# A change to a kernel

A Trainium2 kernel in raw Bass for eight cores. Each change is traced through the code before it is run; then its result is given, and at the end why.

## The inputs

From the reference program:

~~~python
D_MODEL = 1024
BATCH = 16
SEQ = 4096
DEPTH = 1
DEC_BATCH = 8
DEC_SEQ = 16
PAST_LEN = 4096
N_ATT_HEADS = 8
HEAD_DIM = 64
ATT_DIM = N_ATT_HEADS * HEAD_DIM
N_CONV_GROUPS = 8
CONV_DIM = N_CONV_GROUPS * HEAD_DIM
CONV_WIDTH = 3
D_FF = 4 * D_MODEL
Q_BLOCK = 128
NORM_EPS = 1e-6
PROJ_DIM = 3 * ATT_DIM + N_ATT_HEADS + 3 * CONV_DIM
ATT_SCALE = HEAD_DIM ** -0.5
def setup_inputs(seed: int = 0) -> dict:
    key = jax.random.key(seed)
    ks = jax.random.split(key, 24)
    def nrm(k, shape, scale=1.0):
        return jax.random.normal(k, shape, jnp.float32) * scale
    return {
        'x_prompt': nrm(ks[0], (BATCH, SEQ, D_MODEL)),
        'x_sample': nrm(ks[1], (DEC_BATCH, DEC_SEQ, D_MODEL)),
        'cache_k': nrm(ks[2], (DEPTH, DEC_BATCH, PAST_LEN, N_ATT_HEADS, HEAD_DIM)),
        'cache_v': nrm(ks[3], (DEPTH, DEC_BATCH, PAST_LEN, N_ATT_HEADS, HEAD_DIM)),
        'cache_logf': jax.nn.log_sigmoid(3.0 + nrm(ks[4], (DEPTH, DEC_BATCH, PAST_LEN, N_ATT_HEADS))),
        'cache_conv': nrm(ks[5], (DEPTH, DEC_BATCH, CONV_WIDTH - 1, CONV_DIM), 0.5),
        'c_prompt': nrm(ks[6], (BATCH, D_MODEL)),
        'c_sample': nrm(ks[7], (DEC_BATCH, D_MODEL)),
        'w_ada': nrm(ks[8], (DEPTH, D_MODEL, 6 * D_MODEL), 0.2 * D_MODEL ** -0.5),
        'b_ada': nrm(ks[9], (DEPTH, 6 * D_MODEL), 0.01),
        'g_norm1': 1.0 + nrm(ks[10], (DEPTH, D_MODEL), 0.05),
        'g_norm2': 1.0 + nrm(ks[11], (DEPTH, D_MODEL), 0.05),
        'w_in': nrm(ks[12], (DEPTH, D_MODEL, PROJ_DIM), D_MODEL ** -0.5),
        'b_f': 3.0 + nrm(ks[13], (DEPTH, N_ATT_HEADS), 0.5),
        'w_conv': nrm(ks[14], (DEPTH, CONV_WIDTH, CONV_DIM), CONV_WIDTH ** -0.5),
        'g_attn_out': 1.0 + nrm(ks[15], (DEPTH, ATT_DIM), 0.05),
        'g_conv_out': 1.0 + nrm(ks[16], (DEPTH, CONV_DIM), 0.05),
        'w_out': nrm(ks[17], (DEPTH, D_MODEL, D_MODEL), D_MODEL ** -0.5),
        'w_up': nrm(ks[18], (DEPTH, D_MODEL, D_FF), D_MODEL ** -0.5),
        'w_down': nrm(ks[19], (DEPTH, D_FF, D_MODEL), D_FF ** -0.5),
        'w_ada_final': nrm(ks[20], (D_MODEL, 2 * D_MODEL), 0.2 * D_MODEL ** -0.5),
        'b_ada_final': nrm(ks[21], (2 * D_MODEL,), 0.01),
        'g_final': 1.0 + nrm(ks[22], (D_MODEL,), 0.05),
    }
~~~

## The kernel

This version passes the check below. Parts that the changes do not touch are left out, as marked.

~~~python
import contextlib
import numpy as np
import concourse.bass as bass
import concourse.mybir as mybir
from concourse.bass_utils import run_bass_kernel_spmd
F32 = mybir.dt.float32
BF16 = mybir.dt.bfloat16
AF = mybir.ActivationFunctionType
ALU = mybir.AluOpType
D = 1024
NH = 8
HD = 64
ATT = 512
CONV = 512
DFF = 4096
PROJ = 3080
EPS = 1e-6
ATT_SCALE = HD ** -0.5
NCORES = 8
GW = 512
LOOK = 3
PAIR_FILL = 14
OFF_FILL = 9
class Group:
    def __init__(self, idx, si, g, ntok, hist, first, last):
        self.idx, self.si, self.g = idx, si, g
        self.W = min(GW, ntok - g * GW)
        self.ntl = (self.W + 127) // 128
        self.TW = min(128, self.W)
        self.t0 = g * GW
        self.j0 = hist + self.t0 // 128
        self.nk = self.j0 + self.ntl
        self.first, self.last = first, last
        self.sample = hist > 0
        self.steps = [(hl, j) for hl in range(4) for j in range(self.nk)]
# ... lines 36 to 72 left out
class Plan:
    def __init__(self, groups, PT):
        self.groups = groups
        self.bank, self.ordinal, self.before = {}, {}, {}
        self.count = [0] * 8
# ... lines 78 to 82 left out
        NG = len(groups)
        n = ntri = noff = nfac = 0
        for G in groups:
            i = G.idx
            self.step0[i], self.tri0[i], self.off0[i], self.fac0[i] = n, ntri, noff, nfac
# ... lines 88 to 96 left out
        for it in range(-1, NG + 1):
            A = groups[it] if 0 <= it < NG else None
            B = groups[it - 1] if it >= 1 else None
            C = groups[it + 1] if it + 1 < NG else None
# ... lines 101 to 167 left out
    def use(self, key, bank=None, counted=True):
        if bank is None:
            bank = self.ring % 4
            self.ring += 1
        self.bank[key], self.ordinal[key] = bank, self.count[bank]
        self.before[key] = self.latest[bank]
        self.latest[bank] = key
        if counted:
            self.count[bank] += 1
    def block(self, key, last_use):
        self.block_of[key] = len(self.blocks)
        self.blocks.append((key, last_use))
def build_program(cfg):
    S = cfg["S"]
    NSEQ = cfg["NSEQ"]
    PAST = cfg["P"]
    T = cfg["T"]
    PT = PAST // 128
    nc = bass.Bass("TRN2", target_bir_lowering=False)
    def din(name, shape, dt=F32):
        return nc.dram_tensor(name, list(shape), dt, kind="ExternalInput").ap()
    def dout(name, shape, dt=F32):
        return nc.dram_tensor(name, list(shape), dt, kind="ExternalOutput").ap()
    def dscr(name, shape, dt):
        return nc.dram_tensor(name, list(shape), dt, kind="Internal").ap()
# ... lines 193 to 228 left out
    wdn_b = dscr("wdn_b", [DFF, D], BF16)
    groups = []
    def add_groups(s_):
        for g in range(S // GW):
            groups.append(Group(len(groups), s_, g, S, 0, g == 0, g == S // GW - 1))
    add_groups(0)
    groups.append(Group(len(groups), 2, 0, T, PT, True, True))
    for s_ in range(1, NSEQ):
        add_groups(s_)
    NG = len(groups)
    plan = Plan(groups, PT)
    c0_ = 3 * ATT + NH
    in_col = {"q": 0, "k": ATT, "v": 2 * ATT, "b": c0_, "c": c0_ + CONV, "u": c0_ + 2 * CONV}
    def group(it):
        return groups[it] if 0 <= it < NG else None
    def x_rows(G):
        return xs if G.sample else xp[G.si]
    def out_rows(G):
        return (ys, ks, vs, lfs, convs) if G.sample else (yp[G.si], kp[G.si], vp[G.si], lfp[G.si], convp[G.si])
    stack = contextlib.ExitStack()
    def sbuf(name, shape, dt):
        return stack.enter_context(nc.sbuf_tensor(name, list(shape), dt))
    def view(t, off, shape, dt):
        es = 2 if dt == BF16 else 4
        n = int(np.prod(shape[1:]))
        ap = t[:, off // 4:(off + n * es) // 4]
        if dt != F32:
            ap = ap.bitcast(dt)
        if len(shape) == 3:
            ap = ap.rearrange("p (a b) -> p a b", b=shape[2])
        elif len(shape) == 4:
            ap = ap.rearrange("p (a b c) -> p a b c", b=shape[2], c=shape[3])
        return ap
# ... lines 262 to 325 left out
    psum = stack.enter_context(nc.psum_tensor("ps", [128, 8, 512], F32))
    EPSC, SSP, LNP, RSP, SSF, LNF, RSF, SSN, LNN, RSN, STL, STR = 0, 4, 8, 12, 16, 20, 24, 28, 32, 36, 40, 48
    def sem(name):
        return stack.enter_context(nc.semaphore(name))
# ... lines 330 to 335 left out
    d_w = [sem("wring_in%d" % i) for i in range(3)]
    s_silu, s_ce, s_modr, s_mc, s_modc = sem("silu"), sem("c_exp"), sem("modr"), sem("modcol"), sem("modc_made")
    s_arow, d_modd, d_gt1, d_wo, s_fold, d_wob = (sem("A_row"), sem("mod_rows_out"), sem("gt1_in"), sem("wout_in"),
                                                  sem("wout_scaled"), sem("wout_out"))
# ... lines 340 to 362 left out
    s_lcj, s_lc, s_ckT = sem("cache_F_step"), sem("cache_F"), sem("ckT_made")
    ntl0 = [int(v) for v in np.cumsum([0] + [G.ntl for G in groups])]
    tiles_before = [[sum(G.ntl > tl for G in groups[:i]) for tl in range(4)] for i in range(NG + 1)]
    def freed(key):
        k = key[0]
# ... lines 368 to 382 left out
        if k == "v":
            return s_v, ntl0[i] + key[2] + 1
        if k == "S" or k == "SA":
            return s_P, plan.step0[i] + key[2] + 1
        if k == "O":
# ... lines 388 to 392 left out
        if k == "dn":
            return s_dn, 2 * ntl0[i] + key[2] * groups[i].ntl + key[3] + 1
        if k == "st":
            return s_sl, i + 1
        if k == "tp":
            return (s_hPD, s_hPA)[key[2] % 2], 4 * i + 2 * (key[2] // 2) + 2
        if k == "tn":
            return (s_hND, s_hNA)[key[2] % 2], 4 * i + 2 * (key[2] // 2) + 2
        if k == "ot" or k == "ob":
            return s_o, 2 * (2 * ntl0[i] + key[2] * groups[i].ntl + key[3]) + (1 if k == "ot" else 2)
        if k == "u":
            return s_u, 4 * i + key[2] + 1
# ... lines 405 to 413 left out
    def bank(key):
        return psum[:, plan.bank[key], :]
    def claim(e, key):
        old = plan.before[key]
        if old is not None:
            e.wait_ge(*freed(old))
    def written(e, key):
        e.wait_ge(full[plan.bank[key]], plan.ordinal[key] + 1)
    def filled(ins, key):
        ins.then_inc(full[plan.bank[key]], 1)
    def block_in(e, key):
        n = plan.block_of[key]
        if n < 16:
            e.wait_ge(d_wa[n % 3], 16 * (n // 3 + 1))
        else:
            e.wait_ge(d_w[n % 3], 16 * ((n - 16) // 3 + 1))
        return n % 3
    def step_out(e, a):
        G = next(G for G in reversed(groups) if plan.step0[G.idx] <= a)
        i = G.idx
        hl, j = G.steps[a - plan.step0[i]]
        has_off = 1 if G.j0 else 0
        if j == G.nk - 1:
            e.wait_ge(s_pair, 4 * i + hl + 1)
        elif j == G.j0 - 1:
            e.wait_ge(s_off, plan.off0[i] + hl + 1)
        else:
            e.wait_ge(s_back, plan.step0[i] - 4 * i - plan.off0[i] + hl * (G.nk - 1 - has_off) + j + 1 - (has_off if j >= G.j0 else 0))
    def heads_made(i, cc):
        return 4 * sum(not G.sample for G in groups[:i]) + cc + 1
    def pe_program(e):
        def mm(out, lhsT, rhs, start, stop):
            return e.matmul(out, lhsT=lhsT, rhs=rhs, start=start, stop=stop, skip_group_check=True)
        def scores(A, s):
            hl, j = A.steps[s]
            c0 = max(0, j - A.j0) * 128
            TWk = A.TW if j == A.nk - 1 else 128
            ka, kb = ("SA", A.idx, s), ("S", A.idx, s)
            claim(e, ka)
            claim(e, kb)
            mm(bank(ka)[0:TWk, c0:A.W], kT[0:64, hl, j * 128:j * 128 + TWk], qT[0:64, hl, c0:A.W], True, True)
            filled(mm(bank(kb)[0:TWk, c0:A.W], kT[64:128, hl, j * 128:j * 128 + TWk], qT[64:128, hl, c0:A.W], True, True), kb)
        def values(A, s):
# ... lines 457 to 472 left out
            O, L = bank(("O", i, hl)), bank(("L", i, hl))
# ... lines 474 to 516 left out
        def h_transposes(name, G, b):
            key = (name, G.idx, b)
            claim(e, key)
            out = bank(key).bitcast(BF16)
            for cc in range(2):
                for tl in range(G.ntl):
                    ins = e.transpose(out[:, cc * 512 + tl * 128:cc * 512 + tl * 128 + G.TW],
                                      h0[0:G.TW, tl, (2 * b + cc) * 128:(2 * b + cc + 1) * 128], identB[0:G.TW, 0:G.TW])
            filled(ins, key)
        def projection(name, G, s):
            for p in range(4):
                key = (name, G.idx, p)
                claim(e, key)
                for c in range(8):
                    ins = mm(bank(key)[:, 0:G.W], wring[:, s, c, p * 128:(p + 1) * 128], hT[:, c, 0:G.W], c == 0, c == 7)
                filled(ins, key)
        def projection_tile(name, G, s, tl):
            key = (name, G.idx, tl)
            claim(e, key)
            for c in range(8):
                ins = mm(bank(key)[0:G.TW, :], hT[:, c, tl * 128:tl * 128 + G.TW], wring[:, s, c, :], c == 0, c == 7)
            filled(ins, key)
# ... lines 539 to 555 left out
        for it in range(-1, NG + 1):
            A, B, C = group(it), group(it - 1), group(it + 1)
# ... lines 558 to 603 left out
                    e.wait_ge(d_lfc, 16)
                    lf1 = lfc.rearrange("p t h -> p (t h)")
                    claim(e, ("cF",))
                    filled(mm(bank(("cF",))[:, 0:PT * NH], triF[:, :], lf1, True, True), ("cF",))
                    claim(e, ("cG",))
                    filled(mm(bank(("cG",))[:, 0:PT * NH], onesF[:, :], lf1, True, True), ("cG",))
                    for j in range(PT):
                        key = ("ck", j)
                        claim(e, key)
                        e.wait_ge(d_ck[j % 4], 16 * (j // 4 + 1))
                        for p in range(4):
                            ins = e.transpose(bank(key)[:, p * 128:(p + 1) * 128], kst[:, j % 4, p * 128:(p + 1) * 128],
                                              identF[:, :])
                        filled(ins, key)
                key = ("fl", i)
                claim(e, key)
                if i == 0:
                    e.wait_ge(d_wfl, 16)
                e.wait_ge(s_hPD, 4 * i + 4)
                e.wait_ge(s_hPA, 4 * i + 4)
                for tl in range(ntl):
                    for c in range(8):
                        ins = mm(bank(key)[0:TW, tl * NH:(tl + 1) * NH], hT[:, c, tl * 128:tl * 128 + TW], wflb[:, c, :],
                                 c == 0, c == 7)
                filled(ins, key)
                projection("q", C, block_in(e, ("q", i)))
                key = ("cum", i)
                claim(e, key)
                e.wait_ge(s_lf, i + 1)
                lf2 = lfst[:, 0:ntl, :].rearrange("p t h -> p (t h)")
                mm(bank(key)[:, 0:ntl * NH], triF[:, :], lf2, True, True)
                filled(mm(bank(key)[:, 64:64 + ntl * NH], onesF[:, :], lf2, True, True), key)
                projection("u", C, block_in(e, ("u", i)))
                projection("c", C, block_in(e, ("c", i)))
                s = block_in(e, ("k", i))
                for tl in range(ntl):
                    projection_tile("k", C, s, tl)
                s = block_in(e, ("v", i))
                for tl in range(ntl):
                    projection_tile("v", C, s, tl)
                    key = ("kt", i, tl)
                    claim(e, key)
                    e.wait_ge(s_k, ntl0[i] + tl + 1)
                    for p in range(4):
                        ins = e.transpose(bank(key)[:, p * 128:p * 128 + TW], kst[0:TW, tl, p * 128:(p + 1) * 128],
                                          identF[0:TW, 0:TW])
                    filled(ins, key)
            if A is not None:
                TW = A.TW
                e.wait_ge(s_att, 4 * it + 4)
                e.wait_ge(s_z, 4 * it + 4)
                for half in range(2):
                    s = block_in(e, ("o", it, half))
                    for tl in range(A.ntl):
                        for w, key in enumerate((("ot", it, half, tl), ("ob", it, half, tl))):
                            claim(e, key)
                            for c in range(4):
                                ins = mm(bank(key)[0:TW, :], mT[:, 4 * w + c, tl * 128:tl * 128 + TW], wring[:, s, 4 * w + c, :],
                                         c == 0, c == 3)
                            filled(ins, key)
            if C is not None:
                projection("b", C, block_in(e, ("b", C.idx)))
    def act_program(e):
        def ssq(src, G, tl, ss, ln, rs, n, s_sq, s_ln, s_rs):
            TW = G.TW
            e.activation(h0[0:TW, tl, :], src, AF.Square, accum_out=small[0:TW, ss + tl:ss + tl + 1]).then_inc(s_sq, 1)
            e.wait_ge(s_sq, ntl0[G.idx] + tl + 1)
            e.activation(small[0:TW, ln + tl:ln + tl + 1], small[0:TW, ss + tl:ss + tl + 1], AF.Ln, bias=small[0:TW, 0:1],
                         scale=1.0 / n).then_inc(s_ln, 1)
            e.wait_ge(s_ln, ntl0[G.idx] + tl + 1)
            e.activation(small[0:TW, rs + tl:rs + tl + 1], small[0:TW, ln + tl:ln + tl + 1], AF.Exp, scale=-0.5).then_inc(s_rs, 1)
        def modulated(name, G, b, sc, sh, s_h):
            key = (name, G.idx, b)
            written(e, key)
            for cc in range(2):
                c = 2 * b + cc
                e.activation(hT[:, c, 0:G.W], bank(key).bitcast(BF16)[:, cc * 512:cc * 512 + G.W], AF.Identity,
                             bias=modc[:, G.si, sh, c:c + 1], scale=modc[:, G.si, sc, c:c + 1]).then_inc(s_h, 1)
        e.dma_start(out=wo32, in_=w_out.rearrange("(c p) n -> p c n", p=128)).then_inc(d_wo, 16)
        e.wait_ge(d_col, 16 * 13)
        e.activation(ctmp[:, :, :], cT[:, :, :], AF.Exp, scale=-1.0).then_inc(s_ce, 1)
        e.wait_ge(s_eps, 1)
        e.wait_ge(s_modc, 12)
        for it in range(-1, NG + 1):
            A, B, C = group(it), group(it - 1), group(it + 1)
            for kind, s in plan.order[it] if it >= 0 else ():
                if kind == "tn" and s % 2 == 1:
                    modulated("tn", B, s, 2, 3, s_hNA)
                elif kind == "qk":
                    hl, j = A.steps[s]
                    W = A.W
                    a = plan.step0[it] + s
                    c0 = max(0, j - A.j0) * 128
                    TWk = A.TW if j == A.nk - 1 else 128
                    if a >= 4:
                        step_out(e, a - 4)
                    written(e, ("S", it, s))
                    b = plan.bank["SA", it, s]
                    e.activation(Pr[0:TWk, a % 4, :, c0:W], psum[0:TWk, b:b + 2, c0:W], AF.Exp,
                                 scale=ATT_SCALE).then_inc(s_P, 1)
                elif kind == "pv" and A.steps[s][1] == A.nk - 1:
                    hl, W = A.steps[s][0], A.W
                    e.wait_ge(s_pair, 4 * it + hl + 1)
                    if hl > 0:
                        e.wait_ge(s_att, 4 * it + hl)
                    e.activation(rec[:, 0:W], bank(("L", it, hl))[:, 0:W], AF.Ln).then_inc(s_ll, 1)
                    e.wait_ge(s_ll, 4 * it + hl + 1)
                    e.activation(rec[:, 0:W], rec[:, 0:W], AF.Exp, scale=-1.0).then_inc(s_rec, 1)
            if A is not None:
                written(e, ("st", it))
                TW = A.TW
                def by_tile(t, c):
                    return t[0:TW, c:c + 8].rearrange("p (a b) -> p a b", b=4)[:, :, 0:A.ntl]
                e.activation(by_tile(small, STL), by_tile(bank(("st", it)), 0), AF.Ln, bias=small[0:TW, 0:1],
                             scale=1.0 / ATT).then_inc(s_sl, 1)
                e.wait_ge(s_sl, it + 1)
                e.activation(by_tile(small, STR), by_tile(small, STL), AF.Exp, scale=-0.5).then_inc(s_sr, 1)
            if C is not None:
                for tl in range(C.ntl):
                    n = ntl0[C.idx] + tl
                    e.wait_ge(d_xp[n % 2], 16 * (n // 2 + 1))
                    ssq(xin[0:C.TW, n % 2, :], C, tl, SSP, LNP, RSP, D, s_sqP, s_lnP, s_rsP)
                for b in (1, 3):
                    modulated("tp", C, b, 0, 1, s_hPA)
                i, TW, ntl = C.idx, C.TW, C.ntl
                k_dst, v_dst, lf_dst = out_rows(C)[1:4]
                e.wait_ge(s_flx, i + 1)
                e.activation(flx[0:TW, 0:ntl, :], flx[0:TW, 0:ntl, :], AF.Exp, scale=-1.0).then_inc(s_fle, 1)
                e.wait_ge(s_fle, i + 1)
                e.activation(flx[0:TW, 0:ntl, :], flx[0:TW, 0:ntl, :], AF.Ln, bias=1.0).then_inc(s_fll, 1)
            for p in range(4):
                if C is not None:
                    written(e, ("q", C.idx, p))
                    e.copy(qT[:, p, 0:C.W], bank(("q", C.idx, p))[:, 0:C.W]).then_inc(s_q, 1)
                if B is not None and p < B.ntl:
                    e.wait_ge(s_x2, 2 * ntl0[it - 1] + B.ntl + p + 1)
                    ssq(xres[0:B.TW, p, :], B, p, SSF, LNF, RSF, D, s_sqF, s_lnF, s_rsF)
            if C is not None:
                n0 = ntl0[i]
                if i == 0:
                    e.wait_ge(d_modd, 16)
                for cc in range(4):
                    written(e, ("u", i, cc))
                    e.copy(cu[:, cc, 2:2 + C.W], bank(("u", i, cc))[:, 0:C.W]).then_inc(s_u, 1)
                for tl in range(ntl):
                    written(e, ("k", i, tl))
                    e.copy(kst[0:TW, tl, :], bank(("k", i, tl))[0:TW, :]).then_inc(s_k, 1)
                    e.wait_ge(s_k, n0 + tl + 1)
                    e.dma_start(out=k_dst[C.t0 + tl * 128:C.t0 + tl * 128 + TW, :], in_=kst[0:TW, tl, :]).then_inc(d_k, 16)
                for tl in range(ntl):
                    written(e, ("v", i, tl))
                    e.copy(vst[0:TW, tl, :], bank(("v", i, tl))[0:TW, :]).then_inc(s_v, 1)
                    e.wait_ge(s_v, n0 + tl + 1)
                    e.dma_start(out=v_dst[C.t0 + tl * 128:C.t0 + tl * 128 + TW, :], in_=vst[0:TW, tl, :]).then_inc(d_v, 16)
                e.wait_ge(s_lf, i + 1)
                for tl in range(ntl):
                    e.dma_start(out=lf_dst[C.t0 + tl * 128:C.t0 + tl * 128 + TW, :], in_=lfst[0:TW, tl, :]).then_inc(d_lf, 16)
                e.wait_ge(s_kd, n0 + ntl)
                if C.j0 > 0:
                    e.wait_ge(s_ko, plan.off0[i] // 4 + 1)
                e.activation(kfacB[:, 0:C.nk, :], kfac[:, 0:C.nk, :], AF.Exp).then_inc(s_kf, 1)
                e.activation(kfac[:, 0:C.nk, :], kfac[:, 0:C.nk, :], AF.Exp).then_inc(s_kf, 1)
                e.wait_ge(s_dd, n0 + ntl)
                e.activation(dfac[:, 0:ntl, :, 0:ntl], dfac[:, 0:ntl, :, 0:ntl], AF.Exp).then_inc(s_df, 1)
            for p in range(4):
                if A is not None and p < A.ntl:
                    e.wait_ge(s_o, 2 * (2 * ntl0[it] + A.ntl + p) + 2)
                    ssq(xres[0:A.TW, p, :], A, p, SSN, LNN, RSN, D, s_sqN, s_lnN, s_rsN)
    def dve_program(e):
        def down_out(B, half):
            for tl in range(B.ntl):
                m = 2 * ntl0[B.idx] + half * B.ntl + tl
                if m >= 2:
                    e.wait_ge(s_x2, m - 1)
                written(e, ("dn", B.idx, half, tl))
                e.tensor_tensor(tmp[0:B.TW, m % 2, :], bank(("dn", B.idx, half, tl))[0:B.TW, :],
                                modb[0:B.TW, 2, half * 512:half * 512 + 512], ALU.mult).then_inc(s_dn, 1)
        def modulated(name, G, b, sc, sh, s_h):
            key = (name, G.idx, b)
            written(e, key)
            for cc in range(2):
                c = 2 * b + cc
                e.tensor_scalar(hT[:, c, 0:G.W], bank(key).bitcast(BF16)[:, cc * 512:cc * 512 + G.W],
                                modc[:, G.si, sc, c:c + 1], modc[:, G.si, sh, c:c + 1], ALU.mult, ALU.add).then_inc(s_h, 1)
        def first_norm(C):
            for tl in range(C.ntl):
                n = ntl0[C.idx] + tl
                e.wait_ge(s_rsP, n + 1)
                e.tensor_scalar(h0[0:C.TW, tl, :], xin[0:C.TW, n % 2, :], small[0:C.TW, RSP + tl:RSP + tl + 1], None,
                                ALU.mult).then_inc(s_h0P, 1)
            for b in (0, 2):
                modulated("tp", C, b, 0, 1, s_hPD)
        def attended(A, hl):
            e.wait_ge(s_rec, 4 * A.idx + hl + 1)
            e.tensor_tensor(mT[:, hl, 0:A.W], bank(("O", A.idx, hl))[:, 0:A.W], rec[:, 0:A.W], ALU.mult).then_inc(s_att, 1)
        def rescale(A, hl):
            i, W, ntl = A.idx, A.W, A.ntl
            pw = min(W, 128)
            e.wait_ge(s_off, plan.off0[i] + hl + 1)
            for acc in (("O", i, hl), ("L", i, hl)):
                t = bank(acc)[:, 0:W].rearrange("p (t c) -> p t c", c=pw)
                e.tensor_tensor(t, t, cfac[:, hl, 0:ntl].unsqueeze(2).to_broadcast([128, ntl, pw]), ALU.mult).then_inc(s_offs, 1)
        def decay(A, s):
            hl, j = A.steps[s]
            a, t = plan.step0[A.idx] + s, j - A.j0 + 1
            blk = Pr[:, a % 4, :, t * 128:GW].rearrange("p q (i c) -> p q i c", c=128)
            e.wait_ge(s_P, a + 1)
            e.tensor_tensor(blk, blk, dfac[:, t, 2 * hl:2 * hl + 2, t:4].unsqueeze(3).to_broadcast([128, 2, 4 - t, 128]),
                            ALU.mult).then_inc(s_fac, 1)
        def relu(B, f):
            m = 32 * B.idx + f
            if m >= 4:
                e.wait_ge(s_aT, m - 3)
            written(e, ("up", B.idx, f))
            e.tensor_scalar(rbuf[:, m % 4, 0:B.W], bank(("up", B.idx, f))[:, 0:B.W], 0.0, None, ALU.max).then_inc(s_r, 1)
        e.wait_ge(d_col, 16 * 13)
        e.wait_ge(s_ce, 1)
        e.tensor_scalar(ctmp[:, :, :], ctmp[:, :, :], 1.0, None, ALU.add).then_inc(s_silu, 1)
        e.wait_ge(s_silu, 1)
        e.reciprocal(ctmp[:, :, :], ctmp[:, :, :]).then_inc(s_silu, 1)
        e.wait_ge(s_silu, 2)
        e.tensor_tensor(sT[:, :, :], cT[:, :, :], ctmp[:, :, :], ALU.mult).then_inc(s_silu, 1)
        for v in range(16):
            e.wait_ge(d_brow[v % 2], 16 * (v // 2 + 1))
            written(e, ("ada", v))
            e.tensor_tensor(modr[:, v * 512:(v + 1) * 512], bank(("ada", v))[0:4, :], brow[:, v % 2, :],
                            ALU.add).then_inc(s_modr, 1)
        for v in range(8):
            written(e, ("mc", v))
            e.tensor_copy(modcol[:, v, :, :], bank(("mc", v))[:, 0:32].rearrange("p (c s) -> p c s", s=4)).then_inc(s_mc, 1)
        e.wait_ge(s_modr, 16)
        e.scalar_tensor_tensor(modr[:, 7 * D:8 * D], modr[:, 7 * D:8 * D], 1.0, gfrow, ALU.add, ALU.mult).then_inc(s_arow, 1)
        e.wait_ge(s_mc, 8)
        for s_ in range(3):
            for dst, scv, gi in ((0, 1, 0), (2, 4, 1)):
                e.scalar_tensor_tensor(modc[:, s_, dst, :], modcol[:, scv, :, s_], 1.0, gcol[:, gi, :], ALU.add,
                                       ALU.mult).then_inc(s_modc, 1)
            for dst, srcv in ((1, 0), (3, 3)):
                e.tensor_copy(modc[:, s_, dst, :], modcol[:, srcv, :, s_]).then_inc(s_modc, 1)
        e.wait_ge(s_modc, 12)
        e.wait_ge(s_const, 1)
        first_norm(groups[0])
        e.wait_ge(d_gt1, 16 * 3)
        e.wait_ge(d_wo, 16)
        for s_ in range(3):
            for c in range(8):
                e.scalar_tensor_tensor(wob[s_][:, c, :], wo32[:, c, :], gcol[:, 2, c:c + 1], gt1b[s_], ALU.mult,
                                       ALU.mult).then_inc(s_fold, 1)
        for it in range(-1, NG + 1):
            A, B, C = group(it), group(it - 1), group(it + 1)
            if it >= 0:
                waiting = None
                for kind, s in plan.order[it]:
                    if kind == "qk":
                        if s > 0 and A.j0 <= A.steps[s - 1][1] < A.nk - 1:
                            decay(A, s - 1)
                    elif kind == "tn":
                        if s % 2 == 0:
                            modulated("tn", B, s, 2, 3, s_hND)
                    elif kind == "pv":
                        hl, j = A.steps[s]
                        if j == 0 and waiting is not None:
                            attended(A, waiting)
                            waiting = None
                        if j == A.j0 - 1:
                            rescale(A, hl)
                        if j == A.nk - 1:
                            waiting = hl
                    elif s % 8 == 7:
                        relu(B, s // 8)
                        if waiting is not None:
                            attended(A, waiting)
                            waiting = None
                if waiting is not None:
                    attended(A, waiting)
            if B is not None:
                if groups[it - 1].first:
                    e.wait_ge(d_modb, 16 * 3 * (1 + sum(G.first for G in groups[:it - 1])))
                down_out(B, 0)
            if C is not None and it >= 0:
                first_norm(C)
            if B is not None:
                down_out(B, 1)
            if C is not None:
                i, W, TW, ntl, j0, nk = C.idx, C.W, C.TW, C.ntl, C.j0, C.nk
                n0 = ntl0[i]
                if C.sample:
                    written(e, ("cG",))
                    for j in range(PT):
                        if j > 0:
                            e.wait_ge(s_lcj, j)
                        e.tensor_tensor(Eend[:, j + 1, :], bank(("cG",))[:, j * NH:(j + 1) * NH], Eend[:, j, :],
                                        ALU.add).then_inc(s_lc if j == PT - 1 else s_lcj, 1)
                    e.wait_ge(s_lc, 1)
                    written(e, ("cF",))
                    e.tensor_tensor(Ftok[:, 0:PT, :], bank(("cF",))[:, 0:PT * NH].rearrange("p (t h) -> p t h", h=NH),
                                    Eend[:, 0:PT, :], ALU.add).then_inc(s_lc, 1)
                    e.wait_ge(s_lc, 2)
                    for j in range(PT):
                        written(e, ("ck", j))
                        e.tensor_copy(kT[:, :, j * 128:(j + 1) * 128],
                                      bank(("ck", j)).rearrange("p (a t) -> p a t", t=128)).then_inc(s_ckT, 1)
                written(e, ("fl", i))
                for tl in range(ntl):
                    ins = e.tensor_tensor(flx[0:TW, tl, :], bank(("fl", i))[0:TW, tl * NH:(tl + 1) * NH], bfb[0:TW, :], ALU.add)
                ins.then_inc(s_flx, 1)
                if i > 0:
                    e.wait_ge(d_lf, 16 * n0)
                if TW < 128:
                    e.memset(lfst[:, :, :], 0.0).then_inc(s_lfz, 1)
                    e.wait_ge(s_lfz, 1)
                e.wait_ge(s_fll, i + 1)
                e.tensor_scalar(lfst[0:TW, 0:ntl, :], flx[0:TW, 0:ntl, :], -1.0, None, ALU.mult).then_inc(s_lf, 1)
            def final_scaled(tiles):
                for tl in tiles:
                    if B is not None and tl < B.ntl:
                        e.wait_ge(s_rsF, ntl0[it - 1] + tl + 1)
                        e.scalar_tensor_tensor(xres[0:B.TW, tl, :], xres[0:B.TW, tl, :], small[0:B.TW, RSF + tl:RSF + tl + 1],
                                               modb[0:B.TW, 0, :], ALU.mult, ALU.mult).then_inc(s_ym, 1)
            final_scaled((0,))
            if C is not None:
                written(e, ("cum", i))
                for tl in range(ntl):
                    j = j0 + tl
                    if tl > 0:
                        e.wait_ge(s_fc, n0 + tl)
                    e.tensor_tensor(Ftok[:, j, :], bank(("cum", i))[:, tl * NH:(tl + 1) * NH], Eend[:, j, :],
                                    ALU.add).then_inc(s_ft, 1)
                    e.tensor_tensor(Eend[:, j + 1, :], bank(("cum", i))[:, 64 + tl * NH:64 + (tl + 1) * NH], Eend[:, j, :],
                                    ALU.add).then_inc(s_fc, 1)
                    e.wait_ge(s_ft, n0 + tl + 1)
                    e.wait_ge(s_fc, n0 + tl + 1)
                    e.tensor_tensor(kfac[:, j, :], Eend[:, j + 1, :], Ftok[:, j, :], ALU.subtract).then_inc(s_kd, 1)
                if j0 > 0:
                    e.tensor_tensor(kfac[:, 0:j0, :], Eend[:, j0:j0 + 1, :].to_broadcast([128, j0, NH]), Ftok[:, 0:j0, :],
                                    ALU.subtract).then_inc(s_ko, 1)
                for t in range(ntl):
                    e.tensor_tensor(dfac[:, t, :, 0:ntl], Eend[:, j0 + 1:j0 + 1 + ntl, :].rearrange("p i h -> p h i"),
                                    Eend[:, j0 + t, :].unsqueeze(2).to_broadcast([128, NH, ntl]), ALU.subtract).then_inc(s_dd, 1)
            final_scaled((1, 2, 3))
            if C is not None:
                for cc in range(4):
                    e.wait_ge(s_u, 4 * i + cc + 1)
                    written(e, ("c", i, cc))
                    e.tensor_tensor(cu[:, cc, 2:2 + W], bank(("c", i, cc))[:, 0:W], cu[:, cc, 2:2 + W], ALU.mult).then_inc(s_cu, 1)
                if C.sample:
                    e.wait_ge(d_cconv, 16 * 8)
                for cc in range(4):
                    e.wait_ge(s_cu, 4 * i + cc + 1)
                    if not C.sample:
                        e.wait_ge(s_cu0, heads_made(i, cc))
                    e.tensor_scalar(ycv[:, cc, 0:W], cu[:, cc, 0:W], wcv[:, cc, 0:1], None, ALU.mult).then_inc(s_y1, 1)
                for cc in range(4):
                    e.wait_ge(s_y1, 4 * i + cc + 1)
                    e.scalar_tensor_tensor(ycv[:, cc, 0:W], cu[:, cc, 1:1 + W], wcv[:, cc, 1:2], ycv[:, cc, 0:W], ALU.mult,
                                           ALU.add).then_inc(s_y2, 1)
                for cc in range(4):
                    e.wait_ge(s_y2, 4 * i + cc + 1)
                    e.scalar_tensor_tensor(ycv[:, cc, 0:W], cu[:, cc, 2:2 + W], wcv[:, cc, 2:3], ycv[:, cc, 0:W], ALU.mult,
                                           ALU.add).then_inc(s_y3, 1)
                for tl in range(ntl):
                    j = j0 + tl
                    written(e, ("kt", i, tl))
                    e.tensor_copy(kT[:, :, j * 128:j * 128 + TW],
# ... lines 968 to 998 left out
    def pool_program(e):
        def cast(dst, src, c0, n, sem_):
            e.dma_start(out=dst[:, c0:c0 + n], in_=src[:, c0:c0 + n]).then_inc(sem_, 16)
        def x2_sums(B, half):
            for tl in range(B.ntl):
                m = 2 * ntl0[B.idx] + half * B.ntl + tl
                e.wait_ge(s_dn, m + 1)
                x2 = xres[0:B.TW, tl, half * 512:half * 512 + 512]
                e.tensor_tensor(x2, x2, tmp[0:B.TW, m % 2, :], ALU.add).then_inc(s_x2, 1)
        def scaled_values(A, s):
            hl, j = A.steps[s]
            a = plan.step0[A.idx] + s
            TWk = A.TW if j == A.nk - 1 else 128
            if a >= 4:
                step_out(e, a - 4)
            e.tensor_tensor(Vs[0:TWk, a % 4, :].rearrange("p (q d) -> p q d", d=64),
                            Vr[0:TWk, j, hl * 128:hl * 128 + 128].rearrange("p (q d) -> p q d", d=64),
                            kfac[0:TWk, j, 2 * hl:2 * hl + 2].unsqueeze(2).to_broadcast([TWk, 2, 64]),
                            ALU.mult).then_inc(s_Vs, 1)
        def masked(A, s):
            hl, j = A.steps[s]
            a, c0 = plan.step0[A.idx] + s, (j - A.j0) * 128
            TWk = A.TW if j == A.nk - 1 else 128
            e.wait_ge(s_P, a + 1)
            blk = Pr[0:TWk, a % 4, :, c0:c0 + A.TW]
            e.tensor_tensor(blk, blk, triB[0:TWk, 0:A.TW].unsqueeze(1).to_broadcast([TWk, 2, A.TW]), ALU.mult).then_inc(s_tri, 1)
        def att_squares(A, hl):
            e.wait_ge(s_att, 4 * A.idx + hl + 1)
            e.tensor_tensor(sqa[:, hl, 0:A.W], mT[:, hl, 0:A.W], mT[:, hl, 0:A.W], ALU.mult).then_inc(s_sqa, 1)
# ... lines 1028 to 1051 left out
        for it in range(-1, NG + 1):
            A, B, C = group(it), group(it - 1), group(it + 1)
# ... lines 1054 to 1086 left out
            if C is not None and C.sample:
                e.wait_ge(s_pair, 4 * (it + 1))
                for q in range(4):
                    r = PT // 4
                    e.dma_start(out=Vr[:, q * r:(q + 1) * r, :],
                                in_=cv[q * r * 128:(q + 1) * r * 128, :].rearrange("(t p) n -> p t n", p=128)).then_inc(d_cvb, 16)
            def final_shifted(tiles):
                for tl in tiles:
                    if B is not None and tl < B.ntl:
                        e.wait_ge(s_ym, ntl0[it - 1] + tl + 1)
                        y = xres[0:B.TW, tl, :]
                        e.tensor_tensor(y, y, modb[0:B.TW, 1, :], ALU.add).then_inc(s_y, 1)
            if B is not None:
                x2_sums(B, 0)
                x2_sums(B, 1)
            final_shifted((0,))
            if C is not None:
                i, W, TW = C.idx, C.W, C.TW
                if not C.sample:
                    e.wait_ge(s_u, 4 * i + 1)
                    for cc in range(4):
                        if C.first:
                            e.memset(cu[:, cc, 0:2], 0.0).then_inc(s_cu0, 1)
                        else:
                            e.wait_ge(s_ch, 4 * (i - 1) + cc + 1)
                            e.tensor_copy(cu[:, cc, 0:2], chist[:, cc, :]).then_inc(s_cu0, 1)
            final_shifted((1, 2, 3))
            if C is not None:
                if C.first and i > 0:
                    e.wait_ge(d_cv, 16 * 8 * sum(G.last for G in groups[:i]))
                for cc in range(4):
                    e.wait_ge(s_cu, 4 * i + cc + 1)
                    if not C.sample:
                        e.wait_ge(s_cu0, heads_made(i, cc))
                    e.tensor_copy(chist[:, cc, :], cu[:, cc, W:W + 2]).then_inc(s_ch, 1)
                if i == 0:
                    e.wait_ge(d_wob, 16 * 3)
                for tl in range(C.ntl):
                    e.wait_ge(s_v, ntl0[i] + tl + 1)
                    e.tensor_copy(Vr[0:TW, C.j0 + tl, :], vst[0:TW, tl, :]).then_inc(s_Vr, 1)
                for cc in range(4):
                    e.wait_ge(s_z, 4 * i + cc + 1)
                    e.tensor_tensor(sqc[:, cc, 0:W], mT[:, 4 + cc, 0:W], mT[:, 4 + cc, 0:W], ALU.mult).then_inc(s_sqc, 1)
    def sp_program(e):
        def col(dst, src):
            e.dma_start(out=dst, in_=src.rearrange("(c p) -> p c", p=128), allow_slow_non_contiguous=True).then_inc(d_col, 16)
        def block(key, src):
            n = plan.block_of[key]
            old = plan.blocks[n - 3][1]
            if old[0] == "dnr":
                if old[3] < 3:
                    e.wait_ge(s_dnr, 6 * old[1] + 3 * old[2] + old[3] + 1)
                else:
                    written(e, ("dn", old[1], old[2], groups[old[1]].ntl - 1))
            else:
                written(e, old)
            e.dma_start(out=wring[:, n % 3, :, :], in_=src.rearrange("(c p) n -> p c n", p=128)).then_inc(d_w[n % 3], 16)
        def load_x(it, C, tl):
            n = ntl0[C.idx] + tl
            if n >= 2:
                e.wait_ge(s_h0P, n - 1)
            if it >= 0 and tl == 0:
                e.wait_ge(s_pair, 4 * (it + 1))
            rows = x_rows(C)
            e.dma_start(out=xin[0:C.TW, n % 2, :], in_=rows[C.t0 + tl * 128:C.t0 + tl * 128 + C.TW, :]).then_inc(d_xp[n % 2], 16)
        def load_x_again(A, half, tl):
            m = 2 * ntl0[A.idx] + half * A.ntl + tl
            if m >= 4:
                e.wait_ge(s_o, 2 * (m - 4) + 1)
            e.dma_start(out=xrs[0:A.TW, m % 4, :],
                        in_=x_rows(A)[A.t0 + tl * 128:A.t0 + tl * 128 + A.TW, half * 512:half * 512 + 512]).then_inc(d_xr[m % 4], 16)
        def load_mod_rows(si):
            for dst, v in ((0, 7), (1, 6), (2, 5)):
                e.dma_start(out=modb[:, dst, :], in_=modd[si, v * D:(v + 1) * D].partition_broadcast(128)).then_inc(d_modb, 16)
        def conv_out(G):
            e.wait_ge(s_ch, 4 * G.idx + 4)
            conv_dst = out_rows(G)[4]
            for j_ in range(2):
                for cc in range(4):
                    e.dma_start(out=conv_dst[j_, cc * 128:(cc + 1) * 128].rearrange("(p o) -> p o", o=1),
                                in_=chist[:, cc, j_:j_ + 1], allow_slow_non_contiguous=True).then_inc(d_cv, 16)
        col(gcol[:, 0, :], g1)
        col(gcol[:, 1, :], g2)
        col(gcol[:, 2, 0:4], g_att)
        col(gcol[:, 2, 4:8], g_conv)
        for j_ in range(3):
            col(wcv[:, :, j_], w_conv[j_])
        e.dma_start(out=bfb[:, :], in_=b_f.partition_broadcast(128)).then_inc(d_col, 16)
        for s_ in range(4):
            col(cT[:, :, s_], cvec[s_])
        e.dma_start(out=gfrow, in_=g_f.partition_broadcast(4)).then_inc(d_col, 16)
        load_x(-1, groups[0], 0)
        load_x(-1, groups[0], 1)
        for v in range(16):
            src = b_ada[v * 512:(v + 1) * 512] if v < 12 else b_adaf[(v - 12) * 512:(v - 11) * 512]
            if v >= 2:
                e.wait_ge(s_modr, v - 1)
            e.dma_start(out=brow[:, v % 2, :], in_=src.partition_broadcast(4)).then_inc(d_brow[v % 2], 16)
        load_x(-1, groups[0], 2)
        load_x(-1, groups[0], 3)
        e.wait_ge(s_arow, 1)
        e.dma_start(out=modd[:, :], in_=modr).then_inc(d_modd, 16)
        e.wait_ge(d_modd, 16)
        for s_ in range(3):
            e.dma_start(out=gt1b[s_], in_=modd[s_, 2 * D:3 * D].partition_broadcast(128)).then_inc(d_gt1, 16)
        load_mod_rows(groups[0].si)
        for s_ in range(3):
            e.wait_ge(s_fold, 8 * (s_ + 1))
            e.dma_start(out=wout_b[s_].rearrange("(c p) n -> p c n", p=128), in_=wob[s_]).then_inc(d_wob, 16)
        for it in range(-1, NG + 1):
            A, B, C = group(it), group(it - 1), group(it + 1)
            if B is not None:
                for b in range(8):
                    if it == 1 and b % 4 == 0:
                        e.wait_ge(d_cup[b // 4], 16)
                    block(("up", it - 1, b), wup_b[:, b * 512:(b + 1) * 512])
                    if b == 1 and A is not None and A.last:
                        conv_out(A)
            def dn(half, oc):
                if B is not None:
                    if it == 1 and oc == 0:
                        e.wait_ge(d_cdn[half], 16)
                    block(("dn", it - 1, half, oc), wdn_b[oc * 1024:(oc + 1) * 1024, half * 512:(half + 1) * 512])
            def x_tiles(tiles):
                if C is not None and it >= 0:
                    for tl in tiles:
                        if tl < C.ntl:
                            load_x(it, C, tl)
            for oc in range(4):
                dn(0, oc)
            x_tiles((0, 1))
            for oc in range(3):
                dn(1, oc)
            x_tiles((2, 3))
            dn(1, 3)
            if C is not None and C.sample:
                written(e, ("dn", it - 1, 1, B.ntl - 1))
                e.dma_start(out=lfc, in_=clf.rearrange("(t p) h -> p t h", p=128)).then_inc(d_lfc, 16)
                for j in range(PT):
                    if j >= 4:
                        written(e, ("ck", j - 4))
                    e.dma_start(out=kst[:, j % 4, :], in_=ck[j * 128:(j + 1) * 128, :]).then_inc(d_ck[j % 4], 16)
            def in_block(name):
                if it == -1:
                    e.wait_ge(d_cin[name], 16)
                block((name, C.idx), win_b[:, in_col[name]:in_col[name] + 512])
            if C is not None:
                in_block("q")
                in_block("u")
            if A is not None:
                if C is not None:
                    e.wait_ge(s_h0P, ntl0[C.idx + 1])
                else:
                    e.wait_ge(s_pair, 4 * (it + 1))
                for tl in range(A.ntl):
                    load_x_again(A, 0, tl)
            if C is not None:
                in_block("c")
                if C.sample:
                    written(e, ("u", C.idx, 3))
                    for j_ in range(2):
                        for cc in range(4):
                            e.dma_start(out=cu[:, cc, j_:j_ + 1], in_=cconv[j_, cc * 128:(cc + 1) * 128].rearrange("(p o) -> p o", o=1),
                                        allow_slow_non_contiguous=True).then_inc(d_cconv, 16)
                in_block("k")
            def y_out(tiles):
                for tl in tiles:
                    if B is not None and tl < B.ntl:
                        e.wait_ge(s_y, ntl0[it - 1] + tl + 1)
                        e.dma_start(out=out_rows(B)[0][B.t0 + tl * 128:B.t0 + tl * 128 + B.TW, :],
                                    in_=xres[0:B.TW, tl, :]).then_inc(d_y[tl], 16)
            y_out((0, 1))
            if C is not None:
                in_block("v")
            y_out((2, 3))
            if B is not None and A is not None and A.first:
                load_mod_rows(A.si)
            if A is not None:
                if it == 0:
                    e.wait_ge(d_wob, 16 * 3)
                block(("o", it, 0), wout_b[A.si, :, 0:512])
                block(("o", it, 1), wout_b[A.si, :, 512:1024])
# ... lines 1269 to 1277 left out
        for tl in range(4):
# ... lines 1279 to 1281 left out
        def _(e):
            pe_program(e)
        @block.scalar
        def _(e):
            act_program(e)
        @block.vector
        def _(e):
            dve_program(e)
        @block.gpsimd
        def _(e):
            pool_program(e)
        @block.sync
        def _(e):
            sp_program(e)
# ... lines 1296 to 1298 left out
def make_in_map(inp, core, cfg):
    NSEQ = cfg["NSEQ"]
# ... lines 1301 to 1320 left out
_CFG = dict(S=4096, NSEQ=2, P=4096, T=16, SAMPLE=True)
def kernel(**inputs):
# ... lines 1323 to 1328 left out
    S, T = cfg["S"], cfg["T"]
# ... lines 1330 to 1343 left out
~~~

## The check

Each version is built for the chip and then run in the instruction-level simulator with its race detector on. The run must end, and the outputs must be finite and agree with the reference within bounds. A version can fail by a data race, a semaphore race, a deadlock, NaN or inf, wrong values, a read of memory that it has not written, or a refusal by the build. The simulator fills memory that was never written with NaN and refuses most reads of bytes that still belong to an earlier tile.

## Change 1, to the kernel above

~~~diff
--- before.py
+++ after.py
@@ -683,7 +683,6 @@
         e.wait_ge(d_col, 16 * 13)
         e.activation(ctmp[:, :, :], cT[:, :, :], AF.Exp, scale=-1.0).then_inc(s_ce, 1)
         e.wait_ge(s_eps, 1)
-        e.wait_ge(s_modc, 12)
         for it in range(-1, NG + 1):
             A, B, C = group(it), group(it - 1), group(it + 1)
             for kind, s in plan.order[it] if it >= 0 else ():
@@ -723,6 +722,8 @@
                     n = ntl0[C.idx] + tl
                     e.wait_ge(d_xp[n % 2], 16 * (n // 2 + 1))
                     ssq(xin[0:C.TW, n % 2, :], C, tl, SSP, LNP, RSP, D, s_sqP, s_lnP, s_rsP)
+                if C.idx == 0:
+                    e.wait_ge(s_modc, 12)
                 for b in (1, 3):
                     modulated("tp", C, b, 0, 1, s_hPA)
                 i, TW, ntl = C.idx, C.TW, C.ntl
@@ -791,6 +792,7 @@
                 e.wait_ge(s_rsP, n + 1)
                 e.tensor_scalar(h0[0:C.TW, tl, :], xin[0:C.TW, n % 2, :], small[0:C.TW, RSP + tl:RSP + tl + 1], None,
                                 ALU.mult).then_inc(s_h0P, 1)
+        def first_modulated(C):
             for b in (0, 2):
                 modulated("tp", C, b, 0, 1, s_hPD)
         def attended(A, hl):
@@ -828,6 +830,8 @@
             written(e, ("ada", v))
             e.tensor_tensor(modr[:, v * 512:(v + 1) * 512], bank(("ada", v))[0:4, :], brow[:, v % 2, :],
                             ALU.add).then_inc(s_modr, 1)
+            if v == 11:
+                first_norm(groups[0])
         for v in range(8):
             written(e, ("mc", v))
             e.tensor_copy(modcol[:, v, :, :], bank(("mc", v))[:, 0:32].rearrange("p (c s) -> p c s", s=4)).then_inc(s_mc, 1)
@@ -842,7 +846,7 @@
                 e.tensor_copy(modc[:, s_, dst, :], modcol[:, srcv, :, s_]).then_inc(s_modc, 1)
         e.wait_ge(s_modc, 12)
         e.wait_ge(s_const, 1)
-        first_norm(groups[0])
+        first_modulated(groups[0])
         e.wait_ge(d_gt1, 16 * 3)
         e.wait_ge(d_wo, 16)
         for s_ in range(3):
@@ -882,6 +886,7 @@
                 down_out(B, 0)
             if C is not None and it >= 0:
                 first_norm(C)
+                first_modulated(C)
             if B is not None:
                 down_out(B, 1)
             if C is not None:
~~~

### Trace

1. The diff, hunk by hunk.
   - ACT preamble: `e.wait_ge(s_modc, 12)` is removed from before the loop.
   - ACT, C part: the same wait reappears for `C.idx == 0`, after the `ssq` loop and before `modulated("tp", ...)`. The calls it used to gate touch `xin`, `h0`, `small`, `s_sqP`, `s_lnP` and `s_rsP`.
   - DVE: `first_norm` is split. The modulation of b = 0, 2 (`hT`, `modc`, `s_hPD`) becomes `first_modulated`.
   - DVE ada loop: at `v == 11`, `first_norm(groups[0])` is called (`s_rsP`, `xin`, `h0`, `s_h0P`).
   - DVE after `s_const`: only `first_modulated(groups[0])` remains.
   - DVE main loop: `first_norm(C)` is followed by `first_modulated(C)`.

2. ACT hunks. Does any ACT read of `modc` now precede its writing? With it = -1, `plan.order` is skipped and A is None, so ACT goes straight to `ssq` for four tiles. `ssq` reads `xin` and `small[0:TW, 0:1]` (the eps column, covered by `e.wait_ge(s_eps, 1)`). The first `modc` reader is `modulated("tp", C, 1, ...)`, behind the moved wait. Later groups follow it on the same in-order queue, and the 12 increments are 3 × (2 + 2) = 12. That closes the question for `modc`.

3. The split itself. In the main loop the two calls stand back to back, so that order equals the old one. At start-up, `first_modulated` still follows `s_modc` 12 and `s_const` 1. `h0` is consumed by the PE transposes; their start-up waits are in left-out lines.

4. `h0` is now written earlier by both ACT (`Square`) and DVE. Could start-up data share those bytes? The allocations and views are left out (lines 262 to 325), so this cannot be settled here and carries no weight in the finding.

5. What does the moved `first_norm(groups[0])` need? Group 0 has W = min(512, 4096) = 512 and ntl = 4, with ntl0[0] = 0, so n = 0..3. Each trip has `e.wait_ge(s_rsP, n + 1)`: thresholds 1, 2, 3, 4. `s_rsP` comes from ACT's `ssq`, each behind `e.wait_ge(d_xp[n % 2], 16 * (n // 2 + 1))`.
   - n = 0: d_xp[0] ≥ 16. n = 1: d_xp[1] ≥ 16.
   - n = 2: d_xp[0] ≥ 32. n = 3: d_xp[1] ≥ 32.

6. Who issues those loads, and when? SP runs `load_x(-1, groups[0], 0)` and `load_x(-1, groups[0], 1)`, then the whole 16-trip brow loop, and only afterwards `load_x(-1, groups[0], 2)` and tile 3. The brow loop contains `if v >= 2: e.wait_ge(s_modr, v - 1)`.
   - v = 2 needs s_modr ≥ 1.
   - v = 12 needs 11, v = 13 needs 12.
   - v = 14 needs 13, v = 15 needs 14.

7. What value has `s_modr` when DVE enters `first_norm`? The printed increment is one per ada trip: after v = 0 it is 1, after v = 11 it is 12. Trip v = 12, which would make it 13, comes after the inserted call.
   - SP therefore passes v = 13 and stops at v = 14, with 12 against 13.
   - Tiles 0 and 1 are loaded, ACT brings `s_rsP` to 2, and DVE normalises n = 0 and 1, giving `s_h0P` = 2.
   - DVE then waits at n = 2 for `s_rsP` ≥ 3.
   - ACT waits at n = 2 for d_xp[0] ≥ 32, which holds 16.
   - SP waits for `s_modr` ≥ 13, held up by DVE.

8. Is there an exit from this ring? The other condition in `load_x` for n = 2, `s_h0P` ≥ 1, is met, but that call is never reached. Only `load_x` increments `d_xp` in the printed code, and SP's stream has no other path around the brow loop. Before the change, DVE finished all 16 trips first, so `s_modr` reached 16 and SP got to tiles 2 and 3. The skill's architecture overview says each engine has its own instruction stream and synchronizes only through semaphores; a blocked wait therefore holds that stream. The ring DVE → ACT → SP → DVE is closed, whatever the timing.

9. Remaining: the folds of `wo32` sit behind the stalled DVE. No new operand form is introduced: the moved `tensor_scalar` has its former operands.

10. Weighing. The stall is certain on every schedule from the printed waits. Early `h0` writes remain a possible race only through an unseen alias, and could be reported sooner if such an alias exists. The forecast is a run that stops during start-up, with DVE at tile 2 of group 0, ACT at the load of that tile, and SP at brow trip 14.

Verdict before the run: it deadlocks (chance of passing: 2 in 100).

### Result

The version deadlocked.

~~~text
DeadlockException: Deadlock detected!
simulate(): machine quiescent with 5 timeline(s) still parked — deadlock:
  Core 0: DVE waits for ACT, ACT waits for SP, SP waits for DVE.
  Core 0: DVE is stuck at I-38188 (EventSemaphore, just before kernel.py:793): xP_rstd (Sem151) is 2 and must be >= 3. ACT I-31499 (Activation, kernel.py:674) would add 1, but comes 5 instructions after I-31494, where ACT is stuck; 62 more instructions would add to it.
  Core 0: ACT is stuck at I-31494 (EventSemaphore, just before kernel.py:669): x_in0 (Sem143) is 16 and must be >= 32. SP I-49707 (DMACopy, kernel.py:1156) would add 16, but comes 5 instructions after I-49702, where SP is stuck; 31 more instructions would add to it.
  Core 0: SP is stuck at I-49702 (EventSemaphore, just before kernel.py:1189): modr (Sem133) is 12 and must be >= 13. DVE I-38194 (TensorTensor, kernel.py:831) would add 1, but comes 6 instructions after I-38188, where DVE is stuck; 3 more instructions would add to it.
  Core 0: PE is stuck at I-204 (EventSemaphore, just before kernel.py:553): modr (Sem133) is 12 and must be >= 13. DVE I-38194 (TensorTensor, kernel.py:831) would add 1, but comes 6 instructions after I-38188, where DVE is stuck; 3 more instructions would add to it.
  Core 0: PL is stuck at I-44282 (EventSemaphore, just before kernel.py:1114): u_made (Sem212) is 0 and must be >= 1. ACT I-31527 (TensorCopy, kernel.py:748) would add 1, but comes 33 instructions after I-31494, where ACT is stuck; 67 more instructions would add to it.
~~~

## Trying a fix

Steps 5 to 8 of the trace found this ring: xP_rstd is 2 of 3 for DVE, x_in0 is 16 of 32 for ACT, and modr is 12 of 13 for SP. The two `load_x` calls for tiles 2 and 3 must leave SP after brow 11 and before the wait of trip 14; after brow 13 keeps both `brow` slots supplied.

~~~diff
--- before.py
+++ after.py
@@ -1188,6 +1188,7 @@
                 e.wait_ge(s_modr, v - 1)
             e.dma_start(out=brow[:, v % 2, :], in_=src.partition_broadcast(4)).then_inc(d_brow[v % 2], 16)
-        load_x(-1, groups[0], 2)
-        load_x(-1, groups[0], 3)
+            if v == 13:
+                load_x(-1, groups[0], 2)
+                load_x(-1, groups[0], 3)
         e.wait_ge(s_arow, 1)
         e.dma_start(out=modd[:, :], in_=modr).then_inc(d_modd, 16)
~~~

SP passes trip 13 on `s_modr` 12, then needs `s_h0P` 1 and 2, which DVE gives from tiles 0 and 1 before it needs tile 2. Each `xin` slot is still freed by its own `s_h0P` wait, so all four tiles finish and DVE reaches trip 12. The remaining risks rest on left-out lines: an alias of `h0` with start-up data, or PE transposes that relied on DVE's `s_const` wait preceding `s_h0P`. Both seem less likely than a pass. Chance of passing: 80 in 100.

The patched version passed the check.

The run confirms that with the loads of tiles 2 and 3 issued after brow 13 every wait is met, and that the check finds no race; the patched version was not run on a chip. It cures the fault, keeps the whole change and gives up no part of it. Directly after brow 11 or brow 12 would also fit by the printed waits. The forecast's two risks were guesses at left-out lines; neither showed.

## Why change 1 failed

A wait may stand inside a loop whose trips raise a semaphore only if whatever feeds it can be issued without a later trip of that loop. The rule follows from in-order engine streams that meet only through semaphores. Before the change DVE finished all 16 ada trips before it asked for any tile of group 0, so SP could always leave its brow loop. A chip would hang too, since no schedule can satisfy these waits.

The trace in hindsight. The trace's forecast was right. Step 7 decided it; step 5 supplied the thresholds and step 6 SP's order.

Step 4, on whether `h0` shares bytes with start-up data, rested on left-out lines. The patched version still normalises group 0 early, after v = 11, and passed, so the check found no race there in that version. Step 3 left PE's start-up waits for the transposes to left-out lines as well; the same pass showed no race in them.

To carry over. When a consumer is moved earlier into a loop whose trips raise a semaphore, check for each tile it awaits whether the load is issued before the first wait that needs a later trip of that same loop.
